# A change to a kernel

A Trainium2 kernel in raw Bass. Each change is traced through the code before it is run; then its result is given, and at the end why.

## The inputs

From the reference program:

~~~python
D_MODEL = 1024
BATCH = 1
SEQ = 256
DEPTH = 1
D_CONV = 512
CONV_GROUPS = 8
CONV_WIDTH = 3
HG_HEADS = 4
HG_KD = 128
HG_VD = 128
D_HG = HG_HEADS * HG_KD
D_MIX = D_CONV + D_HG
D_IN = 3 * D_CONV + 4 * D_HG
CHUNK = 32
PEER_HEADS = 8
N_KEYS = 128
N_EXPERTS = N_KEYS * N_KEYS
D_QUERY = 256
HALF_Q = D_QUERY // 2
PEER_TOPK = 16
TOKEN_BLOCK = 128
EPS = 1e-6
N_META = 16
GRID_W = 64
NA_WIN_ROWS = 8
NA_WIN_COLS = 16
NA_HEADS = 8
NA_HEAD_DIM = 64
NA_WIDTH = NA_HEADS * NA_HEAD_DIM
GLA_HEADS = 4
GLA_DK = 64
GLA_DV = 128
GLA_KW = GLA_HEADS * GLA_DK
GLA_VW = GLA_HEADS * GLA_DV
GLA_GATE_RANK = 16
GLA_GATE_TAU = 16.0
GLA_CHUNK = 64
MIX_WIDTH = NA_WIDTH + GLA_VW
IN_COLS = 3 * NA_WIDTH + 2 * GLA_KW + 2 * GLA_VW + 2 * GLA_GATE_RANK
D_FF = 2816
CONV_W = 3
RMS_EPS = 1e-6
_drawn_inputs = setup_inputs
def setup_inputs(seed=0):
    out = dict(first_inputs(seed))
    for name, value in second_inputs(seed + 1).items():
        if name != "x":
            out[name + "_2"] = value
    return out
def setup_inputs(seed=0):
    import zlib
    import numpy as np
    out = dict(_drawn_inputs(seed))
    spreads = {}
    factors = {'hg_lb_logits': 3.21, 'ffn_conv_b_2': 3.546}
    for name, (base, spread) in spreads.items():
        noise = np.random.default_rng([zlib.crc32(name.encode()), seed]).standard_normal(out[name].shape)
        drawn = base * np.exp(spread * noise) if base else spread * noise
        out[name] = __import__('jax').numpy.asarray(drawn.astype(out[name].dtype))
    for name, factor in factors.items():
        out[name] = (out[name] * factor).astype(out[name].dtype)
    return out
~~~

## The kernel

This version passes the check below. Parts that the changes do not touch are left out, as marked.

~~~python
from contextlib import ExitStack
import numpy as np
import concourse.bass as bass
from concourse import mybir
ALU = mybir.AluOpType
ACT = mybir.ActivationFunctionType
AX = mybir.AxisListType
F32 = mybir.dt.float32
F32R = mybir.dt.float32r
U32 = mybir.dt.uint32
P = 128
T = 256
L = 272
NK = 8
D = 1024
EPS = 1e-6
NSLOT = 4
NG = 7
HALVES = (0, 1)
# ... lines 20 to 28 left out
class Stream:
    def __init__(self, sem):
        self.sem, self.n, self.ops, self.seen = sem, 0, [], {}
    def wait(self, *after):
        for tok in after:
            if tok is None:
                continue
            sem, n = tok
            if self.seen.get(id(sem), 0) < n:
                self.seen[id(sem)] = n
                self.ops.append(lambda e, s=sem, m=n: e.wait_ge(s, m))
    def do(self, fn, *after):
        self.wait(*after)
        self.n += 1
        self.ops.append(lambda e: fn(e).then_inc(self.sem, 1))
        return self.sem, self.n
    def quiet(self, fn, *after):
        self.wait(*after)
        self.ops.append(fn)
    def dma(self, fn, line, *after):
        self.wait(*after)
        line[1] += 16
        self.ops.append(lambda e: fn(e).then_inc(line[0], 16))
        return line[0], line[1]
# ... lines 53 to 57 left out
def repeat(ap, n, at=1):
    dims = [list(d) for d in ap.ap]
    return bass.AP(ap.tensor, ap.offset, dims[:at] + [[0, n]] + dims[at:])
def build(nc, xT, metaT, vec, keysT, rpb, w_in, w_out, wq, u_tab, v_tab, w_in2, up_f, up_b, w_o2,
          w_ff1, w_ff2, out):
    ctx = ExitStack()
    with ctx:
        def sb(name, shape, dt=F32):
            return ctx.enter_context(nc.sbuf_tensor(name, shape, dt))
        count = [0]
# ... lines 68 to 74 stand in the diff
        ident = sb("ident", [P, P])
        vecs = sb("vecs", [P, NVEC])
        mask2 = sb("mask2", [P, L * 4])
        mask1 = mask2[:, 0:T * 4]
        iota16 = sb("iota16", [P, 16])
        iota16u = sb("iota16u", [P, 16], mybir.dt.int32)
        eps = sb("eps", [P, 1])
        upz = sb("upz", [32, 512])
        ids = sb("ids", [P, 2 * P], U32)
# ... lines 84 to 90 stand in the diff
        def line():
            lines.append([sem(), 0])
# ... lines 93 to 101 stand in the diff
        ps_free = [None] * 8
        turn = [0]
        held = set()
        def bank():
            b = turn[0] % 8
            turn[0] += 1
            return bank() if b in held else b
        def now(*streams):
            return tuple((q.sem, q.n) for q in streams)
        def alone(fn, *after):
            return pool.do(fn, *after, *now(pool))
        chunks = []
# ... lines 114 to 126 left out
        for j in range(2):
            chunks.append(cols(w_o2, 512 * j, 512 * j + 512))
        for j in range(11):
            v = w_ff1.rearrange("(k p) n -> p k n", p=P)
            chunks.append([(0, v[:, :, 256 * j:256 * j + 256]), (256, v[:, :, 2816 + 256 * j:3072 + 256 * j])])
        v2 = w_ff2.rearrange("(k p) n -> p k n", p=P)
        for n in HALVES:
            for k0, k1 in ((0, 8), (8, 16), (16, 22)):
                chunks.append([(0, v2[:, k0:k1, 512 * n:512 * n + 512])])
        slot_line = [line() for _ in range(NSLOT)]
# ... lines 137 to 170 stand in the diff
        l_k = line()
        key_in = act.dma(lambda e: e.dma_start(KEY, keysT), l_k)
        c_eps = alone(lambda e: e.memset(eps[:, :], EPS))
        c_one = alone(lambda e: e.memset(one[:, :], 1.0))
        a0 = alone(lambda e: e.memset(ident[:, :], 0.0))
        c_id = alone(lambda e: e.affine_select(out=ident[:, :], in_=ident[:, :], compare_op=ALU.not_equal, fill=1.0,
                                                 base=0, pattern=[[-1, P]], channel_multiplier=1), a0)
        alone(lambda e: e.memset(blk[:, :], 0.0))
        alone(lambda e: e.memset(blk[0:64, 0:64], 1.0), (pool.sem, pool.n))
        c_blk = alone(lambda e: e.memset(blk[64:128, 64:128], 1.0))
        a0 = alone(lambda e: e.memset(mask1, 1.0))
        c_m1 = alone(lambda e: e.memset(mask1.rearrange("p (n c) -> p n c", c=32)[:, :, 0:1], 0.0), a0)
        a0 = alone(lambda e: e.iota(iota16u[:, :], pattern=[[1, 16]], base=0, channel_multiplier=0))
        c_io = alone(lambda e: e.tensor_copy(iota16[:, :], iota16u[:, :]), a0)
        c_up0 = alone(lambda e: e.memset(upz[:, :], 0.0))
        l_up = line()
# ... lines 187 to 209 stand in the diff
        def norm_cols(X, tx, Tn, width, gain, out_ap, sq, rs, free=(), sums=None, each=None):
            act.wait(*free)
            if sums:
                b, m = sums
            else:
                b = bank()
                pe.wait(ps_free[b])
                for k in range(8):
                    s = act.do(lambda e, k=k: e.activation(sq[:, k, :], X[:, k, :], ACT.Square), tx[k])
                    m = sum_squares(b, Tn, sq, k, s)
            a = act.do(lambda e: e.activation(rs, ps[b][:, 0:Tn], ACT.Ln, bias=eps[:, 0:1], scale=1.0 / width), m, c_eps)
            ps_free[b] = a
            a = act.do(lambda e: e.activation(rs, rs, ACT.Exp, scale=-0.5), a)
            toks = []
            for k in range(8):
                toks.append(dve.do(lambda e, k=k: e.scalar_tensor_tensor(
                    out=out_ap[:, k, :], in0=X[:, k, :], scalar=V(gain, k), in1=rs, op0=ALU.mult, op1=ALU.mult),
                    a, vec_in))
                if each:
                    each(k, toks[-1])
            return toks
        def mm_cols(w, j, M, X, Tn, after, tx):
            b = bank()
            pe.wait(after, ps_free[b])
            for k in range(NK):
                fn = lambda e, k=k: e.matmul(ps[b][0:M, 0:Tn], w[:, k, 128 * j:128 * j + M], X[:, k, :],
                                             start=(k == 0), stop=(k == NK - 1))
                if k < NK - 1:
                    pe.quiet(fn, tx[k])
            return b, pe.do(fn, tx[NK - 1])
# ... lines 240 to 261 stand in the diff
        b0 = dve.do(lambda e: e.tensor_tensor(e0, l0, mx, ALU.subtract), a)
        b1 = dve.do(lambda e: e.tensor_tensor(e1, l1, mx, ALU.subtract), a)
        a0 = act.do(lambda e: e.activation(e0, e0, ACT.Exp), b0)
        a1 = act.do(lambda e: e.activation(e1, e1, ACT.Exp), b1)
        a = dve.do(lambda e: e.tensor_tensor(t4, e0, e1, ALU.add), a0, a1)
        a = dve.do(lambda e: e.reciprocal(t4, t4), a)
        a0 = dve.do(lambda e: e.tensor_tensor(lb, e0, t4, ALU.mult), a)
        c_lb = dve.do(lambda e: e.tensor_scalar(omlb, lb, -1.0, 1.0, ALU.mult, ALU.add), a0)
        def sigmoid_psum(dst, b, j, m):
            a = act.do(lambda e: e.activation(four(dst)[:, j, :], ps[b][:, 0:T], ACT.Exp, scale=-1.0), m)
            return a
# ... lines 273 to 296 stand in the diff
        t_kh = dve.do(lambda e: e.tensor_scalar(KH, E2, -1.0, 1.0, ALU.mult, ALU.add), fl[-1])
        a = act.do(lambda e: e.activation(E3, E2, ACT.Ln), fl[-1])
        t_G = dve.do(lambda e: e.tensor_tensor_scan(GG, mask1, E3, 0.0, ALU.mult, ALU.add), a, c_m1)
        g3 = GG.rearrange("p (n c) -> p n c", c=32)
        glast = g3[:, :, 31:32]
        t_dec = act.do(lambda e: e.activation(DEC, glast.rearrange("p n c -> p (n c)"), ACT.Exp), t_G)
# ... lines 303 to 305 left out
        a3 = dve.do(lambda e: e.tensor_tensor(E3.rearrange("p (n c) -> p n c", c=32), lastbc, g3, ALU.subtract), t_G)
        a3 = act.do(lambda e: e.activation(E3, E3, ACT.Exp), a3)
        t_qd = dve.do(lambda e: e.tensor_tensor(Q, Q, E1, ALU.mult), a1)
# ... lines 309 to 315 stand in the diff
            b = bank()
            pe.wait(lw, ps_free[b])
            for k in range(NK):
                fn = lambda e, k=k, b=b, i=i, w=w: e.matmul(ps[b][:, :], HT[:, k, 128 * i:128 * i + 128], w[:, k, :],
                                                       start=(k == 0), stop=(k == NK - 1))
                if k < NK - 1:
                    pe.quiet(fn, t_h[k])
            m = pe.do(fn)
# ... lines 324 to 361 stand in the diff
                for i in (1, 2):
                    a = dve.do(lambda e, j=j, y=y, i=i: e.scalar_tensor_tensor(
                        out=y, in0=U[:, j, i:i + 256], scalar=V("conv_w", 4 * i + j), in1=y, op0=ALU.mult, op1=ALU.add), a)
                a = dve.do(lambda e, b=b, y=y: e.tensor_tensor(y, ps[b][:, 0:T], y, ALU.mult), a, m)
# ... lines 366 to 372 stand in the diff
                m = pe.do(lambda e, b=b, j=j: e.matmul(ps[b][:, 0:T], blk[:, :], four(CC)[:, j, :], start=True,
                                                       stop=True), sqc, c_blk, ps_free[b])
                a = act.do(lambda e, b=b, j=j: e.activation(four(RS)[:, j, :], ps[b][:, 0:T], ACT.Ln, bias=eps[:, 0:1],
                                                            scale=1.0 / 64), m, t_h[-1])
                ps_free[b] = a
                yield
            a = act.do(lambda e: e.activation(RS, RS, ACT.Exp, scale=-0.5), a)
            for j in range(4):
# ... lines 381 to 387 stand in the diff
            for i in HALVES:
                b = bank()
                pe.wait(ps_free[b])
                for h in range(4):
                    m = transpose(ps[b][:, 128 * h:128 * h + 128], KE[:, h, 128 * i:128 * i + 128], (t_ke,))
                t_kn.append(act.do(lambda e, b=b, i=i: e.activation(KN3[:, i, :], ps[b][:, :], ACT.Copy), m))
# ... lines 394 to 397 left out
            for i in HALVES:
                b = bank()
                pe.wait(ps_free[b], t_qd, t_kd)
# ... lines 401 to 408 left out
                a = alone(lambda e, v=v: e.affine_select(out=v, in_=v, compare_op=ALU.is_ge, fill=0.0, base=0,
                                                           pattern=[[0, 4], [1, 128]], channel_multiplier=-1), a)
                a = alone(lambda e, v=v: e.affine_select(out=v, in_=v, compare_op=ALU.is_ge, fill=0.0, base=0,
                                                           pattern=[[0, 4], [-32, 4], [0, 32]], channel_multiplier=1), a)
                t_at.append(a)
                yield
            a0 = alone(lambda e: e.memset(mask2[:, :], 1.0), t_G)
            m2v = mask2.rearrange("p (j t) -> p j t", t=L)
# ... lines 417 to 423 stand in the diff
                ob.append(b)
                held.add(b)
                pe.wait(ps_free[b], t_at[i], t_v[i])
# ... lines 427 to 432 left out
            for n in range(8):
                i, r = n // 4, n % 4
                rows = slice(32 * r, 32 * r + 32)
                if n > 0:
                    S = ST[n % 2]
                    for h in range(4):
                        o = 128 * h + 32 * r
                        last = (h == 3 and r == 3)
# ... lines 441 to 447 left out
                pe.wait(ps_free[b], t_kn[i], t_v[i])
# ... lines 449 to 456 left out
                else:
                    for h in range(4):
                        c = slice(128 * h, 128 * h + 128)
                        st = dve.do(lambda e, b=b, S=S, S1=S1, c=c, h=h, n=n: e.scalar_tensor_tensor(
# ... lines 461 to 477 left out
            for half in HALVES:
# ... lines 479 to 481 left out
                a = act.do(lambda e, b=b, half=half: e.activation(E1[:, 512 * half:512 * half + 512], ps[b][:, :], ACT.Ln,
                                                                  bias=eps[:, 0:1], scale=1.0 / 128), m, t_sg)
# ... lines 484 to 488 left out
            for j in range(4):
                t_mix[4 + j] = dve.do(lambda e, j=j: e.scalar_tensor_tensor(
                    out=MIX[:, 4 + j, :], in0=OT[:, j, :], scalar=V("hg_gain", 0), in1=four(E1)[:, j, :],
                    op0=ALU.mult, op1=ALU.mult), a, *a2)
        rec = recurrence()
        for _ in conv_tiles():
            next(rec, None)
# ... lines 496 to 512 stand in the diff
        H0 = arena[:, 4352:6528].rearrange("p (k t) -> p k t", k=8)
        top[0] = 6528
        YA0, X1A, H2A = take(2048), take(1024), take(1024)
        top[0] = 10880
        YA1, X1B, H2B = take(2048), take(1024), take(1024)
        X1N, H2N = (X1A, X1B), (H2A, H2B)
        YA = [YA0[:, 0:1024], YA0[:, 1024:2048], YA1[:, 0:1024], YA1[:, 1024:2048]]
        SC = [take(2048) for _ in HALVES]
        TVs = [take(64) for _ in range(8)]
        TIs = [take(64) for _ in range(2)]
        CVs = [take(32) for _ in range(8)]
        AI, BI, EX, EY = ([take(32) for _ in range(2)] for _ in range(4))
        GT, AA, WW = ([take(128) for _ in HALVES] for _ in range(3))
        SM = take(64)
# ... lines 527 to 537 stand in the diff
        def scores(i, c):
            b = bank()
            pe.wait(ps_free[b], key_in)
# ... lines 541 to 544 left out
            a = act.do(lambda e, b=b, c=c, i=i: e.activation(SC[i][:, 512 * c:512 * c + 512], ps[b][:, :], ACT.Copy), m,
                       *over)
            ps_free[b] = a
            t_sc[i, c] = a
        def turn_rows(src, dst, toks, got, i, c):
            b = bank()
            pe.wait(ps_free[b])
# ... lines 552 to 558 left out
        t_ids, t_gate = {}, {}
        ti_free = [None, None]
        def select(i, c):
# ... lines 562 to 611 left out
            a = dve.do(lambda e: e.tensor_tensor(g3, CV, widen(CV[:, :, 0], 16), ALU.subtract), t2)
            a = act.do(lambda e: e.activation(gt, gt, ACT.Exp), a)
            yield
            a = dve.do(lambda e: e.tensor_reduce(sm, g3, AX.X, ALU.add), a)
            a = dve.do(lambda e: e.reciprocal(sm, sm), a)
# ... lines 617 to 629 stand in the diff
                chosen = select(0, 0)
                for _ in range(17):
                    next(chosen)
                turn_rows(HT, H2N, t_h2, t_h2n, 0, 0)
                turn_rows(HT, H2N, t_h2, t_h2n, 0, 1)
            if c == 1:
                for _ in chosen:
                    pass
                turn_rows(HT, H2N, t_h2, t_h2n, 1, 0)
                turn_rows(HT, H2N, t_h2, t_h2n, 1, 1)
            if c == 2:
                for i in HALVES:
# ... lines 642 to 649 stand in the diff
            gn[0] += 1
            tok = pool.dma(lambda e: e.indirect_dma_start(
                out=gbuf[r], out_offset=None, in_=tab,
                in_offset=bass.IndirectOffsetOnAxis(ap=ids[:, 32 * u + c:32 * u + c + 1], axis=0)),
                g_line[r], g_free[r], t_ids[u], *over)
            return r, tok
        t_y = [None] * 4
        t_pay = [None, None]
        dg_free = [None, None]
        pay = {}
        dn = [0]
        def experts(i, c, before, aside):
            u = 4 * i + c
            for n in range(32):
                r, tok = gather(u_tab, u, n)
                col = 32 * c + n
                a = dve.do(lambda e, i=i, r=r, col=col: e.tensor_tensor_reduce(
# ... lines 667 to 671 left out
            t_w = dve.do(lambda e: e.tensor_tensor(ww, aa, gt, ALU.mult), a, t_gate[u])
            if c == 0:
# ... lines 674 to 677 left out
                pe.wait(ps_free[pay[i][0]], ps_free[pay[i][1]])
            for n in range(32):
                r, tok = gather(v_tab, u, n)
                col = 32 * c + n
                if n % 2:
# ... lines 683 to 687 left out
                    pe.wait(a, tok)
                    for half in HALVES:
                        fn = lambda e, i=i, r=r, d=d, half=half, col=col: e.matmul(
                            ps[pay[i][half]][:, :], DG[d], gbuf[r][:, 512 * half:512 * half + 512],
                            start=(col == 1), stop=(col == 127))
                        m = pe.do(fn)
                    dg_free[d] = m
                    g_free[r] = m
                    t_pay[i] = m
                else:
# ... lines 698 to 704 stand in the diff
                            op1=ALU.add), tok, t_y[y], t_w)
                    t_y[y] = a
                    g_free[r] = a
                aside()
        top[0] = 6528
        nq_at = top[0]
        NQ, NKT, NV, GQK = (take(4 * L).rearrange("p (k t) -> p k t", k=4) for _ in range(4))
        UT = arena[:, 0:8 * L].rearrange("p (k t) -> p k t", k=8)
# ... lines 713 to 718 left out
        def join(i):
# ... lines 720 to 740 left out
            for c in HALVES:
                b = bank()
                pe.wait(ps_free[b])
# ... lines 744 to 753 left out
            act.wait(meta_in)
            sq = SC[i][:, 0:8 * (c1 - c0)].rearrange("p (k t) -> p k t", k=8)
            dve.wait(*scored)
# ... lines 757 to 761 left out
            for q, (dst, sc) in enumerate(((NQ, (0.125,) * 4), (NKT, (1.0,) * 4), (NV, (1.0,) * 4),
# ... lines 763 to 765 left out
                w, lw, s = early[q]
# ... lines 767 to 791 left out
        for _ in first:
            pass
        for _ in join(1):
# ... lines 795 to 798 left out
        GV, GS = (take(4 * L).rearrange("p (k t) -> p k t", k=4) for _ in range(2))
        ZT = take(L)[0:32, :]
        la_at = top[0]
        LA, PR, EB = (take(4 * L) for _ in range(3))
        TOT = take(20).rearrange("p (j n) -> p j n", n=5)
        DC = take(20).rearrange("p (j n) -> p j n", n=5)
        VNA, VGL, KEN = (take(3 * 512).rearrange("p (i n) -> p i n", i=3) for _ in range(3))
        AM = take(128)
# ... lines 807 to 815 stand in the diff
        AG = (AG[:, 0:512], AG[:, 512:1024])
        EA, RG = PP[:, 0:4 * L], PP[:, 4 * L:8 * L]
        SQG = LA
# ... lines 819 to 825 left out
        def natural(name, src, toks, dst):
            for i, (t0, n) in enumerate(TT):
                b = bank()
                pe.wait(ps_free[b])
# ... lines 830 to 880 left out
        def linear():
            w, lw, s = next_chunk()
# ... lines 883 to 888 left out
            tok = {"gv": [], "gs": []}
            for name, dst in (("gv", GV), ("gs", GS)):
                w, lw, s = next_chunk()
# ... lines 892 to 908 left out
            for i, (t0, n) in enumerate(TT):
                for d in HALVES:
                    dst = AM[0:16, 64 * d:64 * d + 64] if i == 0 else (AG, AG2)[i - 1][d]
                    got = []
                    for hh in HALVES:
                        b = bank()
                        pe.wait(ps_free[b], t_g)
# ... lines 916 to 921 left out
                        half = dst.rearrange("p (a b c) -> p b a c", a=2, b=2)[:, hh, :, :]
# ... lines 923 to 927 left out
                    cm, st, base = (-1, 1, 0) if d == 0 else (1, -1, -1)
                    a = alone(lambda e, v=v, n=n, cm=cm, st=st, base=base: e.affine_select(
                        out=v, in_=v, compare_op=ALU.is_ge, fill=0.0, base=base, pattern=[[0, 4], [st, n]],
                        channel_multiplier=cm), a)
                    if i:
                        cm, st, base = (1, -64, 0) if d == 0 else (-1, 64, 63)
                        a = alone(lambda e, v=v, cm=cm, st=st, base=base: e.affine_select(
                            out=v, in_=v, compare_op=ALU.is_ge, fill=0.0, base=base, pattern=[[0, 4], [st, 2], [0, 64]],
                            channel_multiplier=cm), a)
# ... lines 937 to 949 left out
            CH = ((0, 0, 16, 0), (1, 0, 64, 16), (1, 64, 64, 80), (2, 0, 64, 144), (2, 64, 64, 208))
            prevs = {}
            for step in range(4):
                for d in HALVES:
                    for pair in HALVES:
                        n = step if d == 0 else 4 - step
                        prev = prevs.get((d, pair))
                        i, r0, nt, _ = CH[n]
                        j = 2 * d + pair
                        b = bank()
                        pe.wait(ps_free[b], nat["ke", i], nat["gl", i])
                        S = SSB.pop()
                        dst = n + 1 if d == 0 else n - 1
# ... lines 963 to 992 left out
            for h in range(4):
                pair, r = h // 2, slice(64 * (h % 2), 64 * (h % 2) + 64)
                b = bank()
                pe.wait(ps_free[b])
                first = True
                for i, (t0, n) in enumerate(TT):
                    for d in HALVES:
                        tok, aT = a_tok[i, d]
# ... lines 1001 to 1004 left out
                for d in HALVES:
                    for n in range(5):
                        if (d, pair, n) not in SS:
                            continue
                        _, _, nt, c0 = CH[n]
                        last = d == 1 and n == 3
# ... lines 1011 to 1017 left out
            act.wait(later["silu"], *overP)
# ... lines 1019 to 1034 left out
        def neighbours():
# ... lines 1036 to 1071 left out
            def flip(i, h, pt, slot):
                n, P3 = TT[i][1], P3s[i]
                b = bank()
                pe.wait(ps_free[b])
# ... lines 1076 to 1082 left out
            def values(i, h, pt, slot):
                n = TT[i][1]
                if h == 0:
                    O[i] = bank()
                    held.add(O[i])
                    pe.wait(ps_free[O[i]])
# ... lines 1089 to 1096 left out
            def finish(i, m):
# ... lines 1098 to 1114 left out
                pe.wait(ps_free[c])
# ... lines 1116 to 1155 left out
        pe.wait(ps_free[sum_bank])
        for c in range(2):
            w, lw, s = next_chunk()
# ... lines 1159 to 1175 left out
        over3 = now(pe, dve, act, pool)
        deck.close()
        UH, UL = (sb(n, [P, 8, L], F32R) for n in ("uh", "ul"))
        YH, YL = (sb(n, [P, 22, L], F32R) for n in ("yh", "yl"))
        WH, WL = (sb(n, [P, 4, 1024], F32R) for n in ("wh", "wl"))
# ... lines 1181 to 1183 left out
        def cut(n):
            place[0] += n
            assert place[0] <= 4612, place
            return left[:, place[0] - n:place[0]]
        PAD = [cut(274) for _ in range(4)]
        CV2 = [cut(L) for _ in range(4)]
        YT = [cut(L) for _ in HALVES]
# ... lines 1191 to 1229 stand in the diff
            t_ul.append(dve.do(lambda e: e.tensor_tensor(UL[:, k, :], U3[:, k, :], UH[:, k, :], ALU.subtract), t_uh[k],
                               *over3))
        def high(k, t):
            t_uh.append(act.do(lambda e: e.activation(UH[:, k, :], U3[:, k, :], ACT.Copy), t, *over3))
            if k:
                low(k - 1)
        norm_cols(H1, t_h1, L, D, "ffn_pre", U3, SQ5, RS5, each=high)
        low(7)
        squared = now(pe)
        z = None
        for p in PAD:
            alone(lambda e, p=p: e.memset(p[:, 0:1], 0.0), *squared)
# ... lines 1242 to 1248 stand in the diff
        t_yh, t_yl = [None] * 22, [None] * 22
        def gated(k, jj, done):
            yv, yg, y = CV2[2 * jj], CV2[2 * jj + 1], YT[jj]
            a = act.do(lambda e: e.activation(yg, yg, ACT.Gelu_apprx_tanh), done[1])
# ... lines 1253 to 1259 left out
            yt_free[jj] = t_yl[k]
        tails = []
        for c in range(11):
            for jj in HALVES:
                made = []
                for g in HALVES:
                    split_next()
                    q = 2 * jj + g
# ... lines 1268 to 1275 stand in the diff
                    a = act.do(lambda e, b=b, q=q: e.activation(PAD[q][:, 1:273], ps[b][:, 0:L], ACT.Copy), m,
                               pad_free[q], *over3)
                    ps_free[b] = a
                    a = act.do(lambda e, q=q, y=y, idx=idx: e.activation(
                        y, PAD[q][:, 0:L], ACT.Identity, scale=V("fconv_w", idx), bias=V("fconv_b", idx)), a, cv_free[q])
# ... lines 1281 to 1291 left out
        through = now(pe, dve, act)
# ... lines 1293 to 1297 left out
        pe.wait(ps_free[sum_bank])
        for half in HALVES:
            bs = []
            for j in range(4):
                b = bank()
                held.add(b)
                bs.append(b)
                pe.wait(ps_free[b])
# ... lines 1306 to 1313 stand in the diff
                            sums = sum_squares(sum_bank, L, SQ4, k - 1, squares)
                        a = act.do(lambda e, b=bs[j], k=k: e.activation(ZR[:, k, :], ps[b][:, 0:L], ACT.Copy), m,
                                   *through)
                        squares = act.do(lambda e, b=bs[j], k=k: e.activation(SQ4[:, k, :], ps[b][:, 0:L], ACT.Square), m)
                        ps_free[bs[j]] = squares
                        t_zr.append(a)
            held.difference_update(bs)
# ... lines 1321 to 1323 left out
        def last(k, t):
# ... lines 1325 to 1328 left out
        for i in HALVES:
            for c in range(2):
                b = bank()
                pe.wait(ps_free[b])
# ... lines 1333 to 1336 left out
                if c:
                    a = act.do(lambda e, b=b, i=i, c=c: e.activation(OUT[:, i, 512 * c:512 * c + 512], ps[b][:, :],
                                                                     ACT.Copy), m)
                else:
                    a = dve.do(lambda e, b=b, i=i, c=c: e.tensor_copy(OUT[:, i, 512 * c:512 * c + 512], ps[b][:, :]), m)
                ps_free[b] = a
# ... lines 1343 to 1349 stand in the diff
            sp.run(e)
        @block.tensor
        def _(e):
            pe.run(e)
        @block.vector
        def _(e):
            dve.run(e)
        @block.scalar
        def _(e):
            act.run(e)
        @block.gpsimd
        def _(e):
# ... lines 1362 to 1392 left out
~~~

## The check

Each version is built for the chip and then run in the instruction-level simulator with its race detector on. The run must end, and the outputs must be finite and agree with the reference within bounds. A version can fail by a data race, a semaphore race, a deadlock, NaN or inf, wrong values, a read of memory that it has not written, or a refusal by the build. The simulator fills memory that was never written with NaN and refuses most reads of bytes that still belong to an earlier tile.

## Change 1, to the kernel above

~~~diff
--- before.py
+++ after.py
@@ -68,7 +68,7 @@
         def sem():
             count[0] += 1
             return ctx.enter_context(nc.semaphore(f"s{count[0]}"))
-        ring = sb("ring", [P, NSLOT * 4096])
+        ring = sb("ring", [P, 8192])
         bias = sb("bias", [P, 16 * L])
         one = sb("one", [P, P])
         blk = sb("blk", [P, P])
@@ -84,7 +84,12 @@
         tix = sb("tix", [P, 2 * 256], U32)
         AR = 29396
         deck = ctx.enter_context(ExitStack())
-        arena = deck.enter_context(nc.sbuf_tensor("arena", [P, AR], F32))
+        LOW = AR - 4096
+        arena = deck.enter_context(nc.sbuf_tensor("arena", [P, LOW], F32))
+        parts1 = deck.enter_context(ExitStack())
+        WH1, WL1 = (parts1.enter_context(nc.sbuf_tensor(n, [P, 4, 1024], F32R)) for n in ("wh1", "wl1"))
+        XH1, XL1 = (parts1.enter_context(nc.sbuf_tensor(n, [P, 8, T], F32R)) for n in ("xh1", "xl1"))
+        high = []
         ps = [ctx.enter_context(nc.psum_tensor(f"ps{i}", [P, 512], F32)) for i in range(8)]
         pe, dve, act, pool, sp = (Stream(sem()) for _ in range(5))
         lines = []
@@ -93,9 +98,13 @@
             return lines[-1]
         top = [0]
         def take(n):
+            if top[0] < LOW < top[0] + n:
+                top[0] = LOW
             a = top[0]
             top[0] += n
             assert top[0] <= AR, top[0]
+            if a >= LOW:
+                return high[0][:, a - LOW + 8192:a - LOW + 8192 + n]
             return arena[:, a:a + n]
         def V(name, i, n=1):
             return vecs[:, VEC[name] + i:VEC[name] + i + n]
@@ -137,34 +146,42 @@
         slot_free = [None] * NSLOT
         landed = []
         used = [0]
+        FIRST4, LAST4 = 13, 22
+        busy = [False] * NSLOT
+        def place_of(n):
+            return n % (4 if FIRST4 <= n < LAST4 else 2)
         def slot(n):
-            s = n % NSLOT
-            return ring[:, s * 4096:(s + 1) * 4096].rearrange("p (k n) -> p k n", k=NK)
+            s = place_of(n)
+            space = ring if s < 2 else high[0]
+            s %= 2
+            return space[:, s * 4096:(s + 1) * 4096].rearrange("p (k n) -> p k n", k=NK)
         def load_next():
-            n = len(landed)
-            if n == len(chunks):
-                return
-            tok = None
-            for off, src in chunks[n]:
-                k, m = src.shape[1], src.shape[2]
-                dst = slot(n)[:, 0:k, off:off + m]
-                tok = sp.dma(lambda e, d=dst, s=src: e.dma_start(d, s), slot_line[n % NSLOT], slot_free[n % NSLOT])
-            landed.append(tok)
+            while len(landed) < len(chunks):
+                n = len(landed)
+                q = place_of(n)
+                if busy[q] or (q > 1 and not high):
+                    return
+                busy[q] = True
+                for off, src in chunks[n]:
+                    k, m = src.shape[1], src.shape[2]
+                    dst = slot(n)[:, 0:k, off:off + m]
+                    tok = sp.dma(lambda e, d=dst, s=src: e.dma_start(d, s), slot_line[q], slot_free[q])
+                landed.append(tok)
         def next_chunk():
             n = used[0]
             used[0] += 1
-            return slot(n), landed[n], n % NSLOT
+            return slot(n), landed[n], place_of(n)
         def done_chunk(s, tok):
             slot_free[s] = tok
+            busy[s] = False
             load_next()
-        XT = arena[:, AR - 4096:AR - 2048].rearrange("p (k t) -> p k t", k=8)
+        XT = arena[:, 6528:8576].rearrange("p (k t) -> p k t", k=8)
         xv = xT.rearrange("(k p) t -> p k t", p=P)
         x_in = []
         for k in range(0, 8, 2):
             l_x = line()
             x_in += [sp.dma(lambda e, k=k: e.dma_start(XT[:, k:k + 2, :], xv[:, k:k + 2, :]), l_x)] * 2
-        for _ in range(NSLOT):
-            load_next()
+        load_next()
         l_v = line()
         vec_in = act.dma(lambda e: e.dma_start(vecs[:, :], vec), l_v)
         KEY = arena[:, 0:2048].rearrange("p (g n) -> p g n", g=16)
@@ -187,23 +204,15 @@
         act_up = act.dma(lambda e: e.dma_start(upz[0:16, 0:256], up_f), l_up, c_up0)
         act_up = act.dma(lambda e: e.dma_start(upz[16:32, 256:512], up_b), l_up)
         c_b0 = alone(lambda e: e.memset(bias[:, :], 0.0))
+        later = {}
         bi = bias.rearrange("p (g t) -> p g t", g=16)
         l_b = line()
-        for r in range(4):
+        def load_bias(r):
             half, i = r % 2, r // 2
             for h in range(8):
                 src = bass.AP(rpb.tensor, (h * 7 + 3 - r) * 64 * 31 + 15, [[30, 64], [64 * 31, 4], [1, 64]])
                 dst = bi[64 * half:64 * half + 64, 2 * h + i, 16:L].rearrange("p (a c) -> p a c", c=64)
-                b_in = sp.dma(lambda e, d=dst, s=src: e.dma_start(d, s), l_b, c_b0)
-        for half in HALVES:
-            for r in range(4):
-                v = bi[64 * half:64 * half + 64, :, 16 + 64 * r:80 + 64 * r]
-                a0 = alone(lambda e, v=v: e.affine_select(
-                    out=v[:, :, 0:48], in_=v[:, :, 0:48], compare_op=ALU.is_ge, fill=-3.0e38, base=8,
-                    pattern=[[0, 16], [1, 48]], channel_multiplier=-1), b_in)
-                c_bias = alone(lambda e, v=v: e.affine_select(
-                    out=v[:, :, 16:64], in_=v[:, :, 16:64], compare_op=ALU.is_ge, fill=-3.0e38, base=-9,
-                    pattern=[[0, 16], [-1, 48]], channel_multiplier=1), a0)
+                later["bias"] = sp.dma(lambda e, d=dst, s=src: e.dma_start(d, s), l_b, c_b0)
         def sum_squares(b, Tn, sq, k, s):
             return pe.do(lambda e: e.matmul(ps[b][:, 0:Tn], one[:, :], sq[:, k, :], start=(k == 0), stop=(k == 7)),
                          s, c_one)
@@ -240,22 +249,81 @@
         def transpose(dst, src, after):
             n = src.shape[0]
             return pe.do(lambda e: e.transpose(dst, src, ident[0:n, 0:n]), c_id, *after)
-        HT = arena[:, AR - 2048:AR].rearrange("p (k t) -> p k t", k=8)
+        def splitter(jobs, WH, WL, after, N):
+            ready, free, at = [], [None] * 4, [0]
+            def ahead():
+                n = len(ready)
+                if n == len(jobs):
+                    return
+                c, nk, j, last = jobs[n]
+                src = slot(c)[:, 0:nk, 128 * j:128 * j + 128]
+                hi, lo = (x[:, n % 4, 0:128 * nk].rearrange("p (k n) -> p k n", n=128) for x in (WH, WL))
+                a = act.do(lambda e: e.activation(hi, src, ACT.Copy), landed[c], free[n % 4], *after)
+                a = dve.do(lambda e: e.tensor_tensor(lo, src, hi, ALU.subtract), a, landed[c], free[n % 4], *after)
+                ready.append((hi, lo, a))
+                if last:
+                    done_chunk(place_of(c), a)
+            def products(b, H, Lo, th, tl, k0, k1, ks):
+                n = at[0]
+                at[0] += 1
+                hi, lo, t = ready[n]
+                pe.wait(t)
+                for k in range(k0, k1):
+                    for x, (W, X, tx) in enumerate(((hi, H, th), (lo, H, th), (hi, Lo, tl))):
+                        fn = lambda e, W=W, X=X, k=k, x=x: e.matmul(
+                            ps[b][:, 0:N], W[:, k - k0, :], X[:, k, :], start=(k == 0 and x == 0),
+                            stop=(k == ks - 1 and x == 2))
+                        if k == k1 - 1 and x == 2:
+                            m = pe.do(fn, tx[k])
+                        else:
+                            pe.quiet(fn, tx[k])
+                free[n % 4] = m
+                return m
+            return ahead, products
+        HT = arena[:, 10880:12928].rearrange("p (k t) -> p k t", k=8)
         top[0] = 2176
         MIX = take(8 * T).rearrange("p (k t) -> p k t", k=8)
-        SQ = take(8 * T).rearrange("p (k t) -> p k t", k=8)
+        SQF = take(8 * T)
+        SQ = SQF.rearrange("p (k t) -> p k t", k=8)
+        top[0] = 8576
         RS = take(4 * T)
-        t_h = norm_cols(XT, x_in, T, D, "norm_mix", HT, SQ, RS[:, 0:T])
+        jobs = [(c, 8, j, j == 3) for c in (0, 1, 3, 4, 5, 6, 7, 8, 9, 10, 11, 12) for j in range(4)]
+        ahead, products1 = splitter(jobs, WH1, WL1, (), T)
+        t_xh, t_xl = [None] * 8, [None] * 8
+        x_read = [()]
+        def low_part(k, X):
+            t_xl[k] = dve.do(lambda e: e.tensor_tensor(XL1[:, k, :], X[:, k, :], XH1[:, k, :], ALU.subtract), t_xh[k],
+                             *x_read[0])
+        def high_part(k, X, t):
+            t_xh[k] = act.do(lambda e: e.activation(XH1[:, k, :], X[:, k, :], ACT.Copy), t, *x_read[0])
+        def both_parts(X):
+            def each(k, t):
+                high_part(k, X, t)
+                if k:
+                    low_part(k - 1, X)
+                if k == 7:
+                    low_part(k, X)
+            return each
+        def mm_next():
+            ahead()
+            b = bank()
+            pe.wait(ps_free[b])
+            return b, products1(b, XH1, XL1, t_xh, t_xl, 0, 8, 8)
+        ahead()
+        t_h = norm_cols(XT, x_in, T, D, "norm_mix", HT, SQ, RS[:, 0:T], each=both_parts(HT))
+        ahead()
+        ahead()
         def four(a):
             return a.rearrange("p (k t) -> p k t", k=4)
         U = take(4 * 258).rearrange("p (k t) -> p k t", k=4)
+        DEC = take(32)
+        lbt = take(24)
+        top[0] = 12928
         CC, CB = take(1024), take(1024)
         z0 = alone(lambda e: e.memset(U[:, :, 0:2], 0.0))
         Q, KH, GG, VN, SG = take(1024), take(1024), take(1024), take(1024), take(1024)
         E1, E2, E3 = take(1024), take(1024), take(1024)
         KN, AT = take(1024), take(1024)
-        DEC = take(32)
-        lbt = take(24)
         l0, l1 = V("lb", 0, 4), V("lb", 4, 4)
         mx, e0, e1, lb, omlb, t4 = (lbt[:, 4 * i:4 * i + 4] for i in range(6))
         a = dve.do(lambda e: e.tensor_tensor(mx, l0, l1, ALU.max), vec_in)
@@ -273,24 +341,20 @@
         def finish_sigmoid(dst, toks):
             a = dve.do(lambda e: e.tensor_scalar(dst, dst, 1.0, None, ALU.add), *toks)
             return dve.do(lambda e: e.reciprocal(dst, dst), a)
-        w, lw, s = next_chunk()
         ts, tq = [], []
         for j in range(4):
-            b, m = mm_cols(w, j, P, HT, T, lw, t_h)
+            b, m = mm_next()
             ts.append(sigmoid_psum(E1, b, j, m))
             tq.append(act.do(lambda e, b=b, j=j: e.activation(four(Q)[:, j, :], ps[b][:, 0:T], ACT.Copy,
                                                               scale=float(P) ** -0.5), m))
             ps_free[b] = tq[-1]
-        done_chunk(s, m)
         a = finish_sigmoid(E1, ts)
         t_q = dve.do(lambda e: e.tensor_tensor(Q, Q, E1, ALU.mult), a, *tq)
-        w, lw, s = next_chunk()
         ts = []
         for j in range(4):
-            b, m = mm_cols(w, j, P, HT, T, lw, t_h)
+            b, m = mm_next()
             ts.append(sigmoid_psum(E2, b, j, m))
             ps_free[b] = ts[-1]
-        done_chunk(s, m)
         a = finish_sigmoid(E2, ts)
         fl = [dve.do(lambda e, j=j: e.tensor_scalar(four(E2)[:, j, :], four(E2)[:, j, :], omlb[:, j:j + 1],
                                                     lb[:, j:j + 1], ALU.mult, ALU.add), a, c_lb) for j in range(4)]
@@ -309,7 +373,7 @@
         t_kd = dve.do(lambda e: e.tensor_tensor(E2, E2, KH, ALU.mult), a2)
         t_ke = dve.do(lambda e: e.tensor_tensor(E3, E3, KH, ALU.mult), a3)
         QD, KD, KE = four(Q), four(E2), four(E3)
-        w, lw, s = next_chunk()
+        w, lw, s = slot(2), landed[2], place_of(2)
         t_v = []
         VN3 = VN.rearrange("p (i n) -> p i n", i=2)
         for i in HALVES:
@@ -324,38 +388,32 @@
             t_v.append(act.do(lambda e, b=b, i=i: e.activation(VN3[:, i, :], ps[b][:, :], ACT.Copy), m))
             ps_free[b] = t_v[-1]
         done_chunk(s, m)
-        w, lw, s = next_chunk()
         ts, tg = [], []
         for j in range(4):
-            b, m = mm_cols(w, j, P, HT, T, lw, t_h)
+            b, m = mm_next()
             ts.append(act.do(lambda e, b=b, j=j: e.activation(four(E1)[:, j, :], ps[b][:, 0:T], ACT.Exp, scale=-1.0),
                              m, t_qd))
             tg.append(act.do(lambda e, b=b, j=j: e.activation(four(SG)[:, j, :], ps[b][:, 0:T], ACT.Copy), m))
             ps_free[b] = tg[-1]
-        done_chunk(s, m)
         a = finish_sigmoid(E1, ts)
         t_sg = dve.do(lambda e: e.tensor_tensor(SG, SG, E1, ALU.mult), a, *tg)
         t_mix = [None] * 8
         t_cc, t_u, t_cb = [], [], []
         def conv_tiles():
-            w, lw, s = next_chunk()
             for j in range(4):
-                b, m = mm_cols(w, j, P, HT, T, lw, t_h)
+                b, m = mm_next()
                 t_cc.append(act.do(lambda e, b=b, j=j: e.activation(four(CC)[:, j, :], ps[b][:, 0:T], ACT.Copy), m))
                 ps_free[b] = t_cc[-1]
-                yield
-            done_chunk(s, m)
-            w, lw, s = next_chunk()
+                load_bias(j)
+                yield
             for j in range(4):
-                b, m = mm_cols(w, j, P, HT, T, lw, t_h)
+                b, m = mm_next()
                 t_u.append(dve.do(lambda e, b=b, j=j: e.tensor_tensor(U[:, j, 2:258], ps[b][:, 0:T], four(CC)[:, j, :],
                                                                       ALU.mult), m, t_cc[j]))
                 ps_free[b] = t_u[-1]
                 yield
-            done_chunk(s, m)
-            w, lw, s = next_chunk()
             for j in range(4):
-                b, m = mm_cols(w, j, P, HT, T, lw, t_h)
+                b, m = mm_next()
                 y = four(CB)[:, j, :]
                 a = dve.do(lambda e, j=j, y=y: e.tensor_scalar(y, U[:, j, 0:256], V("conv_w", j), None, ALU.mult),
                            t_u[j], z0)
@@ -366,7 +424,6 @@
                 ps_free[b] = a
                 t_cb.append(a)
                 yield
-            done_chunk(s, m)
             sqc = act.do(lambda e: e.activation(CC, CB, ACT.Square), *t_cb, t_u[-1])
             for j in range(4):
                 b = bank()
@@ -381,7 +438,6 @@
                 t_mix[j] = dve.do(lambda e, j=j: e.scalar_tensor_tensor(
                     out=MIX[:, j, :], in0=four(CB)[:, j, :], scalar=V("conv_gain", j), in1=four(RS)[:, j, :],
                     op0=ALU.mult, op1=ALU.mult), a)
-        later = {}
         def recurrence():
             KN3 = KN.rearrange("p (i n) -> p i n", i=2)
             t_kn = []
@@ -417,7 +473,7 @@
             alone(lambda e: e.memset(m2v[:, :, 0:1], 0.0), a0)
             later["m2"] = alone(lambda e: e.memset(
                 m2v[:, :, 16:L].rearrange("p j (n c) -> p j n c", c=64)[:, :, :, 0:1], 0.0))
-            ST = [take(512) for _ in range(2)]
+            ST = [SQF[:, 512 * i:512 * i + 512] for i in range(2)]
             ob = []
             for i in HALVES:
                 b = bank()
@@ -496,17 +552,30 @@
         for _ in rec:
             pass
         c_m2 = later["m2"]
+        b_in = later["bias"]
+        for half in HALVES:
+            for r in range(4):
+                v = bi[64 * half:64 * half + 64, :, 16 + 64 * r:80 + 64 * r]
+                a0 = alone(lambda e, v=v: e.affine_select(
+                    out=v[:, :, 0:48], in_=v[:, :, 0:48], compare_op=ALU.is_ge, fill=-3.0e38, base=8,
+                    pattern=[[0, 16], [1, 48]], channel_multiplier=-1), b_in)
+                c_bias = alone(lambda e, v=v: e.affine_select(
+                    out=v[:, :, 16:64], in_=v[:, :, 16:64], compare_op=ALU.is_ge, fill=-3.0e38, base=-9,
+                    pattern=[[0, 16], [-1, 48]], channel_multiplier=1), a0)
         t_x1 = []
+        x_read[0] = now(pe)
+        for k in range(8):
+            high_part(k, MIX, t_mix[k])
+            low_part(k, MIX)
         for c in range(2):
-            w, lw, s = next_chunk()
             for j in range(4):
-                b, m = mm_cols(w, j, P, MIX, T, lw, t_mix)
+                b, m = mm_next()
                 a = dve.do(lambda e, b=b, k=4 * c + j: e.tensor_tensor(XT[:, k, :], ps[b][:, 0:T], XT[:, k, :], ALU.add),
                            m, t_h[-1])
                 ps_free[b] = a
                 t_x1.append(a)
-            done_chunk(s, m)
-        t_h2 = norm_cols(XT, t_x1, T, D, "norm_ffn", HT, SQ, RS[:, 0:T], (t_mix[3], m))
+        x_read[0] = now(pe)
+        t_h2 = norm_cols(XT, t_x1, T, D, "norm_ffn", HT, SQ, RS[:, 0:T], (t_mix[3], m), each=both_parts(HT))
         over = now(pe, dve, act)
         top[0] = 2176
         QT = take(4096).rearrange("p (g t) -> p g t", g=16)
@@ -527,11 +596,9 @@
         DG = [take(128) for _ in range(2)]
         NEG = -3.0e38
         gbuf = []
-        while top[0] + 1024 <= AR - 4096:
+        while top[0] + 1024 <= LOW:
             gbuf.append(take(1024))
         first_bufs = len(gbuf)
-        gbuf += [arena[:, AR - 1024 * (i + 1):AR - 1024 * i] for i in range(4)]
-        NG = len(gbuf)
         EARLY = 6 * first_bufs
         t_qt, t_sc = [], {}
         t_x1n, t_h2n = [[], []], [[], []]
@@ -617,13 +684,11 @@
             t_gate[u] = dve.do(lambda e: e.tensor_tensor(g3, g3, widen(sm, 16), ALU.mult), a)
             yield
         for c in range(4):
-            w, lw, s = next_chunk()
             for j in range(4):
-                b, m = mm_cols(w, j, P, HT, T, lw, t_h2)
+                b, m = mm_next()
                 a = act.do(lambda e, b=b, g=4 * c + j: e.activation(QT[:, g, :], ps[b][:, 0:T], ACT.Copy), m, *over)
                 ps_free[b] = a
                 t_qt.append(a)
-            done_chunk(s, m)
             scores(0, c)
             scores(1, c)
             if c == 0:
@@ -642,8 +707,15 @@
                     turn_rows(XT, X1N, t_x1, t_x1n, i, 0)
                     xt_read = turn_rows(XT, X1N, t_x1, t_x1n, i, 1)
         ht_read = m
+        parts1.close()
+        high.append(deck.enter_context(nc.sbuf_tensor("high", [P, 12288], F32)))
+        used[0] = FIRST4
+        slot_free[2:4] = [m, m]
+        load_next()
+        gbuf += [high[0][:, 8192 + 1024 * i:9216 + 1024 * i] for i in range(4)]
+        NG = len(gbuf)
         g_line = [line() for _ in range(NG)]
-        g_free = [None] * first_bufs + [ht_read, ht_read, xt_read, xt_read]
+        g_free = [None] * first_bufs + [ht_read] * 4
         gn = [0]
         def gather(tab, u, c):
             r = gn[0] % first_bufs if gn[0] < EARLY else (gn[0] - EARLY) % NG
@@ -698,7 +770,7 @@
                     y = 2 * i + n // 2 % 2
                     if t_y[y] is None:
                         a = dve.do(lambda e, i=i, r=r, col=col, y=y: e.tensor_scalar(
-                            YA[y], gbuf[r], WW[i][:, col:col + 1], None, ALU.mult), tok, t_w, *over)
+                            YA[y], gbuf[r], WW[i][:, col:col + 1], None, ALU.mult), tok, t_w, ht_read, xt_read, *over)
                     else:
                         a = dve.do(lambda e, i=i, r=r, col=col, y=y: e.scalar_tensor_tensor(
                             out=YA[y], in0=gbuf[r], scalar=WW[i][:, col:col + 1], in1=YA[y], op0=ALU.mult,
@@ -807,9 +879,10 @@
         AG2 = (take(512), take(512))
         SSB = [take(128) for _ in range(16)]
         RS2 = take(L)
+        PM = take(128)
+        PT = [take(384)]
         PP = take(8 * L)
-        PM = take(128)
-        PT = [take(384) for _ in range(3)]
+        PT += [take(384) for _ in HALVES]
         ON = [take(512) for _ in HALVES]
         MS = take(96)
         AG = NV.rearrange("p k t -> p (k t)")
@@ -1191,39 +1264,8 @@
         SQ5, RS5 = left[:, 0:8 * L].rearrange("p (k t) -> p k t", k=8), RS4
         LEAD = 3
         jobs = [(8, [0, 2, 1, 3])] * 11 + [(8, range(4)), (8, range(4)), (6, range(4))] * 2
-        jobs = [(c, nk, j, x == 3) for c, (nk, js) in enumerate(jobs) for x, j in enumerate(js)]
-        w_ready, w_free = {}, [None] * 4
-        chunk = [None]
-        def split_next():
-            n = len(w_ready)
-            if n == len(jobs):
-                return
-            c, nk, j, last = jobs[n]
-            if chunk[0] is None:
-                chunk[0] = next_chunk()
-            w, lw, s = chunk[0]
-            src = w[:, 0:nk, 128 * j:128 * j + 128]
-            hi, lo = (x[:, n % 4, 0:128 * nk].rearrange("p (k n) -> p k n", n=128) for x in (WH, WL))
-            a = act.do(lambda e: e.activation(hi, src, ACT.Copy), lw, w_free[n % 4], *over3)
-            a = dve.do(lambda e: e.tensor_tensor(lo, src, hi, ALU.subtract), a, lw, w_free[n % 4], *over3)
-            w_ready[n] = (hi, lo, a)
-            if last:
-                done_chunk(s, a)
-                chunk[0] = None
-        def products(n, b, H, Lo, th, tl, k0, k1, ks):
-            hi, lo, t = w_ready[n]
-            pe.wait(t)
-            for k in range(k0, k1):
-                for x, (W, X, tx) in enumerate(((hi, H, th), (lo, H, th), (hi, Lo, tl))):
-                    fn = lambda e, W=W, X=X, k=k, x=x: e.matmul(
-                        ps[b][:, 0:L], W[:, k - k0, :], X[:, k, :], start=(k == 0 and x == 0),
-                        stop=(k == ks - 1 and x == 2))
-                    if k == k1 - 1 and x == 2:
-                        m = pe.do(fn, tx[k])
-                    else:
-                        pe.quiet(fn, tx[k])
-            w_free[n % 4] = m
-            return m
+        jobs = [(LAST4 + c, nk, j, x == 3) for c, (nk, js) in enumerate(jobs) for x, j in enumerate(js)]
+        split_next, products = splitter(jobs, WH, WL, over3, L)
         split_next()
         t_uh, t_ul = [], []
         def low(k):
@@ -1242,7 +1284,6 @@
             z = alone(lambda e, p=p: e.memset(p[:, 273:274], 0.0))
         for _ in range(LEAD - 1):
             split_next()
-        at = 0
         pad_free = [z] * 4
         cv_free = [None] * 4
         yt_free = [None] * 2
@@ -1268,8 +1309,7 @@
                     idx = 22 * g + 2 * c + jj
                     b = bank()
                     pe.wait(ps_free[b])
-                    m = products(at, b, UH, UL, t_uh, t_ul, 0, 8, 8)
-                    at += 1
+                    m = products(b, UH, UL, t_uh, t_ul, 0, 8, 8)
                     for x in tails:
                         next(x, None)
                     y = CV2[q]
@@ -1306,8 +1346,7 @@
             for k0, k1 in ((0, 8), (8, 16), (16, 22)):
                 for j in range(4):
                     split_next()
-                    m = products(at, bs[j], YH, YL, t_yh, t_yl, k0, k1, 22)
-                    at += 1
+                    m = products(bs[j], YH, YL, t_yh, t_yl, k0, k1, 22)
                     if k1 == 22:
                         k = 4 * half + j
                         if squares:
@@ -1343,7 +1382,7 @@
                 o_out = sp.dma(lambda e, i=i, c=c: e.dma_start(out[128 * i:128 * i + 128, 512 * c:512 * c + 512],
                                                                OUT[:, i, 512 * c:512 * c + 512]), l_o, a)
         sp.wait(o_out)
-        assert used[0] == len(chunks), (used, len(chunks))
+        assert len(landed) == len(chunks)
         block = ctx.enter_context(nc.Block())
         @block.sync
         def _(e):
~~~

### Trace

1. The hunks in order.
- `ring` shrinks from 16384 to 8192 columns.
- `arena` becomes `LOW` = 25300 columns. `WH1`, `WL1`, `XH1`, `XL1` sit above it, then `high`. `take` is redirected above `LOW`.
- Slots follow `place_of` with a `busy` list, and `XT` moves to 6528.
- The bias DMAs become `load_bias`.
- `splitter`, `mm_next` and the hi/lo operands arrive. `HT` moves to 10880 and the mixer buffers move.
- Projections q, f, g, the conv ones, `w_out` and `wq` use `mm_next`. v keeps plain fp32.
- `ST` goes into `SQF`, and the bias masks move after the recurrence.
- `parts1.close()`, the `high` allocation and the last four `gbuf` follow.
- The first `YA` write gets two more waits.
- `PM`, `PT`, `PP` are reordered.
- The FFN uses `splitter`, and the final assert changes.

2. Space. Before: 16384 + 29396 = 45780 columns. After: 8192 + 25300 + 12288 = 45780, where 12288 = 4096 + 4096 + 2048 + 2048. `high` is also 12288 and is opened after `parts1.close()`. The new boundary lies at 25300*4 = 101200 bytes, 16 short of a multiple of 32, so alignment could cost a few bytes. Visible residents are ring 32768, bias 17408, three squares 1536, mask2 4352, iotas 128, eps 4, upz 2048, ids 1024, tix 2048 and upper area 150352, in all 211668. The limit is about 212992, and 1324 remain for `vecs` and unseen tensors. `NVEC` is left out. The old sum is equal, so only padding could tip it, and that is a small risk.

3. Do chunks exist when named? At start, n=0 goes to place 0 and n=1 to place 1; n=2 finds `busy[0]`. Three `ahead()` calls split jobs 0 to 2. The i-th `mm_next` splits job i+3. Job 3 ends chunk 0, so chunk 2 loads in place 0. Job 7 (i=4) ends chunk 1, so chunk 3 loads in place 1. Job 8 (i=5) reads `landed[3]`, which is present. `slot(2), landed[2]` is present. Its `done_chunk` loads chunk 4 before job 12 (i=9). The pattern continues to chunk 12.

4. Jobs number 12*4 = 48. Calls to `mm_next` are 4+4+4+12+8+16 = 48, so every split is consumed. Job n rewrites buffer n%4 after `free[n % 4]`, the token of product n-4, which was already issued at i = n-3. The weight slot is released with the DVE token, and that DVE operation waited for the ACT copy. The SP reload is therefore behind both readers.

5. Transition. Chunk 11 in place 1 finishes, chunk 13 loads in place 1, and n=14 stops on `q > 1 and not high`. After `high` exists, 14 goes to 2, 15 to 3 and 16 to 0. `slot_free[2:4] = [m, m]` is the last wq product. PE matmuls complete in program order (the Trainium skill, "TensorE: Matmul & The Clock Gate"), so that token covers every read of `WH1` to `XL1`. Their writers were waited for by those products.

6. Later: 13 done gives 17 (place 1), 14 gives 18 (2), 15 gives 19 (3), 16 gives 20 (0), 17 gives 21 (1). 22 needs place 0 after 20, and 23 place 1 after 21. By the visible calls, four from `early`, three in `linear` and two for `w_o2` make 13..21, so `LAST4` = 22 fits. The FFN adds 17 chunks and alternates two places; job 4c+3 frees chunk c before chunk c+2 is needed.

7. Does the later `def high(k, t)` break `high[0]`? It rebinds the same local name in `build`. After it, `slot` takes `ring` because `s < 2`, `load_next` stops at `q > 1` being false, and the FFN uses `cut`, not `take`. No printed use indexes the function.

8. Activation parts. `XH1` is written by ACT after the DVE token of `HT`, and `XL1` by DVE after `t_xh[k]`. The last `each` call makes low 6 and low 7. Before `MIX` and again before `HT`, `x_read[0] = now(pe)` guards both buffers. The tuple is read at call time, so it is current. Products wait for `th` on two terms and `tl` on the third. All operands are F32R, written as F32R. Only lo*lo is dropped, the FFN's scheme; expert selection is the sensitive consumer, a modest numeric risk.

9. Addresses of the mixer: MIX 2176–4224, SQF –6272, XT 6528–8576, RS –9600, U –10632, DEC and lbt –10688, HT 10880–12928, then 12 buffers of 1024 to 25216, below 25300. No overlap. Omitted lines might call `take`, but none is shown.

10. `ST` over `SQF`: the state writes follow PE work that comes after the first norm's sums; the writing line for n=0 is left out. The next use of `SQ` is after `(t_mix[3], m)`, with `m` a w_out product that waited for `t_xl`, so all PE and DVE uses of `ST` precede it.

11. `YA0` now equals XT's range and `YA1` equals HT's. A first YA write must not overtake the transposes. The added `ht_read, xt_read` state that order for the printed write. X1A covers RS; its copy follows transposes queued behind products that waited for the last norm's DVE work. Whether the omitted expert reduction uses YA as scratch cannot be seen.

12. Gather buffers: DG ends at 21312, so three fit below 25300, as before with `AR - 4096`. The four in `high` wait for `ht_read`. AT (24192–25216) overlaps the third; `over` has PE behind `t_at`, so the pool writes are covered.

13. Last layout, taking a start of 10880 after `GQK` (lines 795–798 are left out): GV, GS 13056; ZT 13328; LA..EB 16592; TOT, DC 16632; VNA.. 21240; AM 21368; AG2 22392; SSB 24440; RS2 24712; PM 24840; PT[0] 25224. `PP` crosses, so top = 25300, then 27476; PT 28244; ON 29268; MS 29364, at most 29396. The reorder absorbs the 76-column gap. Redirected columns start at 8192, clear of slots 2 and 3.

14. Bias: `later = {}` precedes `load_bias`. The four calls run in the first conv loop, each waiting for `c_b0`. `later["bias"]` holds the last total of `l_b`, and the masks wait for it. `recurrence` still finds `later`.

15. FFN tensors take 24512 columns plus `left`, of which `cut` hands out up to 4612, so they reach into the old slot 2. Chunks 14 and 18 were read by PE before `over3`. Deadlock: every token waited for is created earlier in one build order, so no cycle forms.

16. No fault follows from the printed lines. The riskiest new access is the weight DMA and gather into `high` over the live split buffers; `slot_free[2:4] = [m, m]` and `[ht_read] * 4` close it. What remains is unseen `take` or `arena` slices past 25300 and padding. The forecast is a pass.

Verdict before the run: it passes the check (chance of passing: 86 in 100).

### Result

The version failed with a data race.

~~~text
RaceCondition: Serialization hazard (Pool instruction with Q7 core 0 reading SBUF partitions 64-79 then Pool instruction with Q7 core 4 reading SBUF partitions 64-79): the earlier instruction is Pool instruction #42 and engine Pool is only synchronized with Pool instructions through #41 when the current instruction issues; two Q7 cores both reading, or both writing, the same 16 SBUF partitions at the same time can corrupt data and hang the Pool engine (seen on trn2 hardware). Make the Pool engine wait for the earlier instruction's completion before it issues the current one.
Earlier instruction:
I-9173 :  PL TensorScalarAffineSelect out=[dt.float32@bias_set+278752:[[4352, 64], [272, 16], [1, 48]]] in=[R[Pool_val_-10374682_9174], dt.float32@bias_set+278752:[[4352, 64], [272, 16], [1, 48]]] base=-9 pattern=[[0, 16], [-1, 48]] channel_multiplier=1 compare_op=AluOpType.is_ge fill_value=nan  update:S[s4]++1
Current instruction:
I-9181 :  PL DMACopy out=[dt.float32@arena_set+21312:[[25300, 128], [1, 1024]]] in=[dt.float32@in_u_tab_set:[[1024, 16384], [1, 1024]], dt.uint32@ids_set:[[256, 128], [1, 1]], R[Pool_last_index_9179]] queue=qPoolDynamic mode=Copy oob_is_err=True cce_op=AluOpType.bypass single_packet=False ant_dge_precooked=False  update:S[s18]+=16
~~~

## Trying a fix

The earlier instruction is the last bias mask: `half = 1`, base -9, so `v` starts at partition 64, and Q7 cores are counted from there: core 0 reads partitions 64-79. The current one is the first `gather`, into column 21312, the end of `DG`; core 4 reads `ids` on those partitions. Each mask's `alone` waits for its predecessor, so that wait in mask #42 gives Pool only #41. Change 1 moved the masks behind `rec`; before, later `alone` calls waited for them. `gather` waits for `over`, which holds `pe, dve, act` but not `pool`; step 12's "pool writes are covered" concerns `AT` only. Pool must wait for `c_bias` before its first gather. `gather` serves both tables; adding `pool` to `over` would also hold ACT and DVE.

~~~diff
--- before.py
+++ after.py
@@ -724,5 +724,5 @@
                 out=gbuf[r], out_offset=None, in_=tab,
                 in_offset=bass.IndirectOffsetOnAxis(ap=ids[:, 32 * u + c:32 * u + c + 1], axis=0)),
-                g_line[r], g_free[r], t_ids[u], *over)
+                g_line[r], g_free[r], t_ids[u], c_bias, *over)
             return r, tok
         t_y = [None] * 4
~~~

`c_bias` is Pool's own count after all 16 masks, so the first gather issues only when #42 has completed; `seen` drops the repeated waits. The masks wait on bias DMAs queued on SP before the gathers are built, and on nothing that gathers produce, so no deadlock follows. No space is used. The remaining risk is a second fault later in the run, in left-out `YA` uses, the `high` layout or the numerics. Chance of passing: 80 in 100.

The patched version passed the check.

The run bears out the cause: with `c_bias` among the waits of `gather` the check passes, and no second fault shows; the patched version was not run on a chip. This cures the fault. It adds no more order than the first gather needs and gives up only a possible overlap of that gather with the last mask. Adding `pool` to `over` would be another place, not tested.

## Why change 1 failed

The rule is the message's: two Q7 cores must not both read, or both write, the same 16 partitions at once, even where no bytes are shared. Before the change, `z0 = alone(...)` followed the masks and its `now(pool)` waited for the last one; the last printed Pool compute before the gathers started at partition 0.

On a chip the hazard is real. Whether the pair would actually overlap is not run.

The trace in hindsight. Step 14 followed the moved masks only on their input side: "the masks wait for it". It never asked which Pool instruction comes next or what waits for the last mask. Step 12 settled `AT` and did not return to the sixteen masks, which are now issued after `t_at`.

No step asked whether the gather's read of `ids` is ordered after the masks, whose bytes in `bias` are disjoint from it. In the printed code `pool.dma` lacks the `now(pool)` that `alone` adds. What `t_ids[u]` waits for stands in left-out lines; the message shows that it brings no wait for mask #42. The Trainium skill, "GPSIMD Engine Reference", warns that consecutive Pool instructions are not a barrier between cores. The step 16 finding "No fault follows from the printed lines" was false, and with it the forecast of a pass: no printed wait orders the gather after mask #42. The end of `DG` in step 12 agrees with the message, and the patched version passed with no change to space or slots.

To carry over. When one Pool instruction comes after another, compare the partitions that both read, or that both write, and where each operand starts: here a start at 64 against a start at 0 puts two Q7 cores on partitions 64-79. Where that happens, check that the later instruction waits for the earlier one's completion, even if no bytes are shared. Moving Pool compute to stand last before a Pool-issued DMA can lose such a wait.
